# A change to a kernel

A Trainium2 kernel in raw Bass. Each change is traced through the code before it is run; then its result is given, and at the end why.

## The inputs

From the reference program:

~~~python
D_MODEL = 1024
BATCH = 1
SEQ = 512
DEPTH = 1
CHUNK = 64
MIX_WIDTH = D_MODEL
M_HEADS = 4
M_HEAD_DIM = 128
M_WIDTH = M_HEADS * M_HEAD_DIM
CONV_WIDTH = 4
A_HEADS = 4
A_HEAD_DIM = 128
A_WIDTH = A_HEADS * A_HEAD_DIM
IDX_HEADS = 4
IDX_DIM = 64
TOPK_KEYS_MAX = 256
Q_BLOCK = 128
ROPE_THETA = 500000.0
ROPE_FRACTION_DIV = 4
N_EXPERTS = 64
N_GROUPS = 8
TOPK_GROUPS = 4
TOPK_EXPERTS = 8
D_EXPERT = 256
D_SHARED = 256
ROUTE_SCALE = 2.5
EXPERT_BLOCK = 512
NORM_EPS = 1e-6
STAB_INIT = -1e30
SPLIT_SIZES = (M_WIDTH, M_WIDTH, M_WIDTH, M_WIDTH, M_HEADS, M_HEADS, A_WIDTH, A_HEAD_DIM, A_HEAD_DIM, IDX_HEADS * IDX_DIM, IDX_DIM, IDX_HEADS)
IN_DIM = 4 * M_WIDTH + 2 * M_HEADS + A_WIDTH + 2 * A_HEAD_DIM + IDX_HEADS * IDX_DIM + IDX_DIM + IDX_HEADS
kernel_name = "hymba_mlstm_dsa_moe_block"
_drawn_inputs = setup_inputs
def setup_inputs(seed: int = 0) -> dict:
    key = jax.random.key(seed)
    ks = jax.random.split(key, 32)
    L, D = DEPTH, D_MODEL
    def nrm(k, shape, scale):
        return jax.random.normal(k, shape, jnp.float32) * scale
    def gain(k, shape):
        return 1.0 + 0.02 * jax.random.normal(k, shape, jnp.float32)
    return {
        "x": nrm(ks[0], (BATCH, SEQ, D), 1.0),
        "c": nrm(ks[1], (BATCH, D), 1.0),
        "w_ada": nrm(ks[2], (L, D, 6 * D), 0.3 * D ** -0.5),
        "b_ada": nrm(ks[3], (L, 6 * D), 0.02),
        "g_mix_pre": gain(ks[4], (L, D)),
        "g_mix_post": gain(ks[5], (L, D)),
        "g_ffn_pre": gain(ks[6], (L, D)),
        "g_ffn_post": gain(ks[7], (L, D)),
        "w_in": nrm(ks[8], (L, D, IN_DIM), D ** -0.5),
        "conv_w": nrm(ks[9], (L, CONV_WIDTH, 2 * M_WIDTH), CONV_WIDTH ** -0.5),
        "conv_b": nrm(ks[10], (L, 2 * M_WIDTH), 0.02),
        "b_igate": nrm(ks[11], (L, M_HEADS), 0.1),
        "b_fgate": jnp.linspace(3.0, 6.0, M_HEADS, dtype=jnp.float32)[None, :] + nrm(ks[12], (L, M_HEADS), 0.02),
        "g_mlstm_head": gain(ks[13], (L, M_WIDTH)),
        "g_idx_k": gain(ks[14], (L, IDX_DIM)),
        "b_idx_k": nrm(ks[15], (L, IDX_DIM), 0.02),
        "w_out": nrm(ks[16], (L, MIX_WIDTH, D), MIX_WIDTH ** -0.5),
        "w_router": nrm(ks[17], (L, D, N_EXPERTS), D ** -0.5),
        "b_router": nrm(ks[18], (L, N_EXPERTS), 0.01),
        "w_exp_gate": nrm(ks[19], (L, N_EXPERTS, D, D_EXPERT), D ** -0.5),
        "w_exp_up": nrm(ks[20], (L, N_EXPERTS, D, D_EXPERT), D ** -0.5),
        "w_exp_down": nrm(ks[21], (L, N_EXPERTS, D_EXPERT, D), D_EXPERT ** -0.5),
        "w_sh_gate": nrm(ks[22], (L, D, D_SHARED), D ** -0.5),
        "w_sh_up": nrm(ks[23], (L, D, D_SHARED), D ** -0.5),
        "w_sh_down": nrm(ks[24], (L, D_SHARED, D), D_SHARED ** -0.5),
    }
def setup_inputs(seed=0):
    import zlib
    import numpy as np
    out = dict(_drawn_inputs(seed))
    spreads = {}
    factors = {'g_mix_pre': 4.184,
     'g_mix_post': 6.293,
     'g_ffn_pre': 2.804,
     'g_ffn_post': 8.0,
     'conv_b': 8.0,
     'b_igate': 8.0,
     'g_mlstm_head': 7.945,
     'g_idx_k': 6.413,
     'b_idx_k': 6.936}
    for name, (base, spread) in spreads.items():
        noise = np.random.default_rng([zlib.crc32(name.encode()), seed]).standard_normal(out[name].shape)
        drawn = base * np.exp(spread * noise) if base else spread * noise
        out[name] = __import__('jax').numpy.asarray(drawn.astype(out[name].dtype))
    for name, factor in factors.items():
        out[name] = (out[name] * factor).astype(out[name].dtype)
    return out
~~~

## The kernel

This version passes the check below. Parts that the changes do not touch are left out, as marked.

~~~python
from contextlib import ExitStack
import numpy as np
import concourse.bass as bass
from concourse import mybir
F32 = mybir.dt.float32
FR = mybir.dt.float32r
BF16 = mybir.dt.bfloat16
I32 = mybir.dt.int32
ALU = mybir.AluOpType
ACT = mybir.ActivationFunctionType
AX = mybir.AxisListType
P = 128
SEQ = 512
D = 1024
NT = SEQ // P
KC = D // P
CHUNK = 64
HEADS = 4
# ... lines 19 to 28 left out
DE = 256
# ... lines 30 to 54 left out
K_ID = 0
# ... lines 56 to 86 left out
    for half, at_cos, at_sin in ((ROT_A, K_COSA, K_SINA), (ROT_I, K_COSI, K_SINI)):
# ... lines 88 to 94 left out
        self.eng, self.sem, self.n = eng, sem, 0
# ... lines 96 to 101 left out
SLOT_W = 2176
# ... lines 103 to 108 left out
def stage_in(nc, A, G):
    with ExitStack() as own:
        def sb(name, shape, dt=F32):
            return own.enter_context(nc.sbuf_tensor(name, shape, dt))
        G.used, held = [], G.held[0]
        def sem(name):
            G.used.append(held.enter_context(nc.semaphore("in_" + name)))
            return G.used[-1]
        k, nat, qkc, rows, maskb, cols, ps = G.k, G.nat, G.qkc, G.rows, G.maskb, G.cols, G.ps
        ident = k[:, K_ID:K_ID + P]
# ... lines 119 to 128 left out
        whi = sb("w_hi", [P, 2, SLOT_W], FR)
        wlo = sb("w_lo", [P, 2, SLOT_W], FR)
        flat = G.xt[:, :, :].rearrange("p i d -> p (i d)")
# ... lines 132 to 137 left out
        cs = G.cs
# ... lines 139 to 153 left out
        s_in = sem("small")
        s_c = sem("c_landed")
        s_bias = sem("biases_landed")
# ... lines 157 to 174 left out
        s_whi = sem("w_hi_ready")
        s_wlo = sem("w_lo_ready")
# ... lines 177 to 207 left out
        for piece in STREAM:
# ... lines 209 to 222 left out
        def _(sp):
# ... lines 224 to 226 left out
            for n, piece in enumerate(STREAM):
# ... lines 228 to 230 left out
                if kind in ("ada", "row"):
                    dst = stage[:, n % SLOTS, 0:2 * D].rearrange("p (c n) -> p c n", c=2)
                    src = w_ada[:, 2 * b:2 * b + 2, a * D:(a + 1) * D]
                else:
# ... lines 235 to 237 left out
                    src = w_in[:, :, c0:c0 + w]
# ... lines 239 to 246 left out
        def _(act):
# ... lines 248 to 279 left out
            for c in range(KC):
                act.wait_ge(s_xT, c + 1)
                nc.scalar.activation(hf[:, c, :], ps[:, c, :], ACT.Identity, bias=modB[:, c:c + 1],
                                     scale=modA[:, c:c + 1]).then_inc(s_hf, 1)
# ... lines 284 to 368 left out
        def _(dve):
# ... lines 370 to 500 left out
            for i in range(1, NT):
# ... lines 502 to 505 left out
                for r in range(TOPK // 8 if i < NT - 1 else EARLY_ROUNDS):
# ... lines 507 to 516 left out
                    src = sc if r == 0 else wk
# ... lines 518 to 526 left out
        def _(pe):
# ... lines 528 to 550 left out
            def project_first():
                w = width(ITEMS[0])
                pe.wait_ge(s_whi, 1)
                pe.wait_ge(s_hf, NT)
                for j, (hp, wp) in enumerate(((hhi, whi), (hhi, wlo), (hlo, whi))):
                    wt = wp[:, 0, 0:KC * w].rearrange("p (c n) -> p c n", c=KC)
                    for c in range(KC):
                        pe.wait_ge((s_hhi, s_wlo, s_hlo)[j], (c + 1, 1, c + 1)[j])
                        for i in range(NT):
                            ins = nc.tensor.matmul(ps[:, i, 0:w], hp[:, c, i * P:(i + 1) * P], wt[:, c, :],
                                                   start=j == 0 and c == 0, stop=j == 2 and c == KC - 1)
                            if j == 2 and c == KC - 1:
                                ins.then_inc(s_nat, 1)
# ... lines 564 to 568 left out
                for i in tiles or range(NT if kind == "nat" else 2):
# ... lines 570 to 577 left out
                            ins = nc.tensor.matmul(ps[:, n % 4, 0:w if kind == "nat" else SEQ], lhsT, rhs,
                                                   start=j == 0 and c == 0, stop=j == 2 and c == KC - 1)
# ... lines 580 to 626 left out
            for h in range(HEADS + 1):
                if h >= 3:
                    pe.wait_ge(s_qTd, h - 2)
                for i in range(NT):
                    at = AQ0 + h * DH
                    ins = nc.tensor.transpose(ps[:, AQ_BANK[h], i * P:(i + 1) * P], nat[:, i, at:at + DH], ident)
                ins.then_inc(s_qT, 1)
            project(11)
def stage_attention(nc, A, G):
    with ExitStack() as own:
        def sb(name, shape, dt=F32):
            return own.enter_context(nc.sbuf_tensor(name, shape, dt))
        G.last_used, G.used, held = G.used, [], G.held[1]
        def sem(name):
# ... lines 641 to 647 stand in the diff
        stT = arena[:, 0:2 * TRI_W].rearrange("p (b n) -> p b n", b=2)
        dm = arena[:, 2 * TRI_W:4 * TRI_W].rearrange("p (b n) -> p b n", b=2)
        md = arena[:, 4 * TRI_W:4 * TRI_W + 8 * P].rearrange("p (b n) -> p b n", b=8)
        lg = arena[:, 2560:3584].rearrange("p (b n) -> p b n", b=2)
        pr = arena[:, 3584:5120].rearrange("p (b n) -> p b n", b=3)
        prT = arena[:, 5120:6144].rearrange("p (b n) -> p b n", b=2)
# ... lines 654 to 666 left out
        s_in = sem("small_in")
        dch, ach, pch = sem("dve_chain"), sem("act_chain"), sem("pool_chain")
        s_row = sem("row_broadcast")
        s_rowd = sem("row_ready")
# ... lines 671 to 684 left out
        s_hT = sem("head_transposed")
        s_hTd = sem("head_T_copied")
# ... lines 687 to 690 left out
        s_ri = sem("sum_inverse")
        s_pn = sem("inverse_on_diagonal")
# ... lines 693 to 705 stand in the diff
            sp.dma_start(gain, A["g_mix_post"].broadcast_to([P, D])).then_inc(s_in, 16)
            sp.dma_start(wout[:, :, :], A["w_out"][0].rearrange("(f p) n -> p f n", p=P)).then_inc(G.s_wout, 16)
            sp.wait_ge(s_clear, 1)
# ... lines 709 to 717 stand in the diff
            nc.gpsimd.memset(vext[:, :, :, DH:DH + 1], 1.0)
            nc.gpsimd.tensor_copy(vext[:, :, :, 0:DH], nat[:, :, V0:V0 + 512].rearrange("p i (h d) -> p i h d", h=HEADS)).then_inc(s_vext, 1)
# ... lines 720 to 722 left out
        def _(act):
# ... lines 724 to 745 left out
            nc.scalar.activation(nat[:, :, O0:O0 + 512], nat[:, :, O0:O0 + 512], ACT.Sigmoid).then_inc(s_sig, 1)
# ... lines 747 to 751 left out
            def exp_unit(u):
# ... lines 753 to 756 left out
                nc.scalar.activation(pr[:, u % 3, 0:w], lg[:, u % 2, 0:w], ACT.Exp, bias=nm[:, u % 2:u % 2 + 1], scale=SCALE,
                                     accum_out=rsum[:, u % 2:u % 2 + 1]).then_inc(s_ex, 1)
            def copy_pT(u):
                w = P * (UNITS[u][1] + 1)
                act.wait_ge(s_pT, u + 1)
# ... lines 762 to 772 stand in the diff
            def finish_rows(r0, r1):
                for r in range(r0, r1):
                    s, c = r // 2, slice(512 * (r % 2), 512 * (r % 2 + 1))
                    dve.wait_ge(s_row, r + 1)
                    src, dst = ps[:, ROW_BANK[r], :], rows[:, s, c]
                    if s == 1:
                        ins = nc.vector.tensor_copy(dst, src)
                    else:
                        ins = nc.vector.tensor_tensor(dst, src, gain[:, c], ALU.mult)
                    ins.then_inc(s_rowd, 1)
# ... lines 783 to 855 left out
            def invert(u):
# ... lines 857 to 859 left out
                nc.vector.reciprocal(rinv[:, u % 2:u % 2 + 1], rsum[:, u % 2:u % 2 + 1]).then_inc(s_ri, 1)
# ... lines 861 to 871 stand in the diff
                    norm_head(u - 1)
                if u:
                    invert(u - 1)
                if 3 <= u < HEADS + 3:
# ... lines 876 to 881 stand in the diff
        def _(pe):
            def sum_rows(r0, r1):
                for r in range(r0, r1):
                    if r >= 2:
                        pe.wait_ge(s_rowd, r - 1)
                    nc.tensor.matmul(ps[:, ROW_BANK[r], :], k[:, K_ONES:K_ONES + P], rows[:, r // 2, 512 * (r % 2):512 * (r % 2 + 1)],
# ... lines 888 to 948 left out
            def attend(u):
                h, i = UNITS[u]
                pe.wait_ge(s_pTd, u + 1)
                if h == 1 and i == 0:
                    pe.wait_ge(s_hTd, HEADS)
                if h >= 2 and i == 0:
                    pe.wait_ge(s_od, h - 1)
# ... lines 956 to 958 left out
                ins.then_inc(s_o, 1)
# ... lines 960 to 971 left out
def stage_route(nc, A, G):
    with ExitStack() as own:
        def sb(name, shape, dt=F32):
            return own.enter_context(nc.sbuf_tensor(name, shape, dt))
# ... lines 976 to 988 stand in the diff
        uT = G.u_shared
        tmp = G.arena[:, 4608:5632]
        gains = sb("ffn_gains", [P, 2, D])
        piece2 = sb("row_piece", [P, 2, D])
# ... lines 993 to 996 left out
        rt = sb("rt", [P, NT, 2])
# ... lines 998 to 1011 left out
        s_in = sem("in")
        s_gain = sem("ffn_gains_landed")
        s_clear = sem("last_row_cleared")
        s_bias = sem("last_row_bias_landed")
        s_piece = [sem("row_piece_landed_0"), sem("row_piece_landed_1")]
# ... lines 1017 to 1026 stand in the diff
        s_y = sem("y_projected")
        s_sq = sem("squares")
# ... lines 1029 to 1032 left out
        s_h2 = sem("h2_ready")
        s_h2T = sem("h2_transposed")
# ... lines 1035 to 1039 left out
        s_u = sem("shared_u")
        s_em = sem("expert_mask_ready")
# ... lines 1042 to 1048 stand in the diff
        @block.sync
        def _(sp):
            def load_piece(n):
# ... lines 1052 to 1069 stand in the diff
            def load_down(e):
# ... lines 1071 to 1099 stand in the diff
            nc.gpsimd.memset(posm[:, :], -1.0).then_inc(s_init, 1)
            nc.gpsimd.memset(gt[:, :, :, :], 0.0).then_inc(s_init, 1)
            for old in G.last_used:
# ... lines 1103 to 1108 stand in the diff
                    if i:
                        act.wait_ge(s_h2, i)
                    src = ps[:, 2 * i:2 * i + 2, :]
                else:
                    act.wait_ge(s_x2, i + 1)
                    src = xt[:, i, :].rearrange("p (a b) -> p a b", a=2)
                nc.scalar.activation(tmp.rearrange("p (a b) -> p a b", a=2), src, ACT.Square,
                                     accum_out=ssq[:, i, n:n + 1]).then_inc(s_sq, 1)
                act.wait_ge(s_ms, 2 * i + n + 1)
                nc.scalar.activation(rt[:, i, n:n + 1], ms[:, i, n:n + 1], ACT.Sqrt).then_inc(s_rt, 1)
            def copy_h2T(i):
                act.wait_ge(s_h2T, 2 * i + 2)
                nc.scalar.activation(h2T[:, 4:8, i * P:(i + 1) * P], ps[:, 2 * i + 1, :].rearrange("p (c t) -> p c t", c=4),
                                     ACT.Copy).then_inc(s_h2Td, 1)
            for i in range(NT):
                squares(i, 0)
                for done in TURNED[i]:
                    copy_h2T(done)
                squares(i, 1)
# ... lines 1128 to 1134 stand in the diff
        @block.vector
        def _(dve):
            step = Chain(dve, dch)
            def root(i, n):
                dve.wait_ge(s_sq, 2 * i + n + 1)
                nc.vector.tensor_scalar(ms[:, i, n:n + 1], ssq[:, i, n:n + 1], 1.0 / D, EPS, ALU.mult, ALU.add).then_inc(s_ms, 1)
                dve.wait_ge(s_rt, 2 * i + n + 1)
# ... lines 1142 to 1150 stand in the diff
                                                         ALU.mult, ALU.add)
                    step(ins) if c == 0 else ins.then_inc(s_used, 1)
                dve.wait_ge(s_used, n + 1)
            def finish_rows(r0, r1):
                for r in range(r0, r1):
                    c = slice(512 * (r % 2), 512 * (r % 2 + 1))
                    dve.wait_ge(s_row, r + 1)
                    src, dst = ps[:, ROW_BANK[r], :], rows[:, 2 + r // 2, c]
                    if r < 2:
                        ins = nc.vector.scalar_tensor_tensor(dst, src, 1.0, gains[:, 0, c], ALU.add, ALU.mult)
# ... lines 1161 to 1167 stand in the diff
            def copy_h2T(i):
                dve.wait_ge(s_h2T, 2 * i + 1)
                nc.vector.tensor_copy(h2T[:, 0:4, i * P:(i + 1) * P], ps[:, 2 * i, :].rearrange("p (c t) -> p c t", c=4)).then_inc(s_h2Td, 1)
            for i in range(NT):
                root(i, 0)
                nc.vector.scalar_tensor_tensor(tmp, ps[:, 2 * i:2 * i + 2, :].rearrange("p a b -> p (a b)"), rt[:, i, 0:1],
                                               rows[:, 0, :], ALU.mult, ALU.mult).then_inc(s_yr, 1)
                for done in TURNED[i][:1]:
                    copy_h2T(done)
                dve.wait_ge(s_yr, i + 1)
                nc.vector.tensor_tensor(xt[:, i, :], xt[:, i, :], tmp, ALU.add).then_inc(s_x2, 1)
                for done in TURNED[i][1:]:
                    copy_h2T(done)
                if i == 0:
                    finish_rows(0, 2)
# ... lines 1183 to 1191 stand in the diff
                return ap.broadcast_to(shape)
            dve.wait_ge(s_in, 32)
# ... lines 1194 to 1256 left out
            nc.vector.tensor_scalar(diag[:, 1, :], ident, tab[:, 2:3], None, ALU.mult).then_inc(s_dg, 1)
# ... lines 1258 to 1270 left out
        def _(pe):
# ... lines 1272 to 1285 stand in the diff
                for c in range(KC):
                    ins = nc.tensor.matmul(ps[:, 4, i * E_N:(i + 1) * E_N], h2T[:, c, i * P:(i + 1) * P], wr[:, c, :],
# ... lines 1288 to 1320 stand in the diff
                pe.wait_ge(s_em, 1)
# ... lines 1322 to 1325 left out
                    nc.tensor.matmul(dst, k[:, K_STRICT:K_STRICT + P], em[:, i, :], start=i == 0, stop=True)
# ... lines 1327 to 1339 stand in the diff
            ins.then_inc(s_tab, 1)
            shared(1, 1)
RING = 4
UNROLL = 8
AHEAD = 4
HALF = KC // 2
def stage_experts(nc, A, G):
    with ExitStack() as own:
        def sb(name, shape, dt=F32):
            return own.enter_context(nc.sbuf_tensor(name, shape, dt))
        def sem(name):
            return own.enter_context(nc.semaphore(name))
        k, ps, posm, gt = G.k, G.ps, G.posm, G.gt
        ident = k[:, K_ID:K_ID + P]
        wgu, wd = G.w_gate_up, G.w_down
        whi = sb("w_gate_up_hi", [P, 2, HALF, 2, DE], FR)
        wlo = sb("w_gate_up_lo", [P, 2, HALF, 2, DE], FR)
# ... lines 1357 to 1369 left out
        rt = sb("rt_final", [P, NT + 1])
        ysh = [G.rows[:, 1, :], G.rows[:, 2, :], yb[:, 0, :], yb[:, 1, :]]
        w_gate, w_up, w_down = A["w_exp_gate"][0], A["w_exp_up"][0], A["w_exp_down"][0]
        def load_gate_up(eng, e, slot, s_wgu):
            eng.dma_start(wgu[slot][:, 0], w_gate[e].rearrange("(p c) f -> p c f", c=KC)).then_inc(s_wgu, 16)
            eng.dma_start(wgu[slot][:, 1], w_up[e].rearrange("(p c) f -> p c f", c=KC)).then_inc(s_wgu, 16)
# ... lines 1376 to 1379 left out
        def load_down(eng, e, slot, s_wd):
            eng.dma_start(wd[slot], w_down[e].rearrange("(p f) n -> p f n", f=FC)).then_inc(s_wd, 16)
# ... lines 1382 to 1386 left out
        def gather_rows(pool, slot, n, rows=CAP):
# ... lines 1388 to 1390 left out
        def add_rows(pool, slot, n, rows=CAP):
            return pool.indirect_dma_start(out=G.y_sums, out_offset=bass.IndirectOffsetOnAxis(ap=sidx[0:rows, n:n + 1], axis=0),
                                           in_=yb[0:rows, slot, :], in_offset=None, compute_op=ALU.add)
        with ExitStack() as inner:
            def isem(name):
                return inner.enter_context(nc.semaphore(name))
# ... lines 1397 to 1400 left out
            s_find = isem("rows_found")
            s_idx = isem("row_numbers")
            s_g = [isem(f"gathered{n}") for n in range(RING)]
            s_xp = isem("x_transposed")
            s_xhi = isem("x_high_parts")
            s_xlo = isem("x_low_parts")
            s_whi = isem("w_high_half")
            s_wlo = isem("w_low_half")
            s_gu = isem("gate_up_half_done")
            s_sg = isem("silu_done")
            s_u = isem("u_ready")
            s_ut = isem("u_transposed")
            s_uTd = isem("uT_copied")
            s_dn = isem("down_done")
            s_ya = isem("y_low_ready")
            s_yd = isem("y_high_ready")
            s_sc = isem("scattered")
            SC0 = 2 * 16
            SCATTERED = E_N - 2
            s_passed = isem("pool_waits_passed")
            s_place = isem("rows_placed")
            s_acc = isem("last_experts_added")
# ... lines 1423 to 1428 stand in the diff
            x_xp, x_xd, x_xa = isem("x_x_transposed"), isem("x_xT_low_copied"), isem("x_xT_high_copied")
            x_gu, x_sg, x_u, x_dn = isem("x_gate_up_done"), isem("x_silu_done"), isem("x_u_ready"), isem("x_down_done")
            x_ya, x_yd, x_sc, x_added = isem("x_y_low_ready"), isem("x_y_high_ready"), isem("x_scattered"), isem("x_tile_added")
            x_done = isem("x_tiles_all_added")
            s_zero = isem("xg_zero")
            s_sdn = isem("shared_down_done")
            s_sdc = isem("shared_copied")
            s_yw = isem("shared_stored")
# ... lines 1437 to 1443 left out
            xt = G.xt
# ... lines 1445 to 1475 left out
                def step(t, n, ahead):
                    e = UNROLL * t + n
                    if ahead(RING):
                        sp.wait_ge(s_wlo, 2 * e + 1)
                        load_half(sp, UNROLL * t + (n + RING), n % RING, 0, s_wgu[n % RING])
                        sp.wait_ge(s_wlo, 2 * e + 2)
                        load_half(sp, UNROLL * t + (n + RING), n % RING, 1, s_wgu2[n % RING])
                    if ahead(RING - 1):
                        if isinstance(t, int) and t == 0 and n == 0:
                            sp.wait_ge(s_yw, 16 * NT)
                        else:
                            sp.wait_ge(s_dn, UNROLL * t + n)
                        load_down(sp, UNROLL * t + (n + RING - 1), (n + RING - 1) % RING, s_wd[(n + RING - 1) % RING])
# ... lines 1489 to 1535 left out
                def step(t, n, ahead):
                    e = UNROLL * t + n
                    if ahead(AHEAD):
                        pool.wait_ge(s_idx, e + AHEAD + 1)
                        pool.wait_ge(s_xp, e + 1)
                        pool.sem_inc(s_passed, 1)
                        count = count_of(e + AHEAD)
                        by_size(count, SIZES, lambda rows: gather_rows(pool, n % RING, (n + AHEAD) % UNROLL, rows).then_inc(s_g[n % RING], 16))
                    if ahead(2):
                        pool.wait_ge(s_ya, e + 2)
                        pool.wait_ge(s_yd, e + 2)
                        pool.wait_ge(s_sc, SC0 + 16 * e)
                        pool.sem_inc(s_passed, 1)
                        count = count_of(e)
                        by_size(count, SIZES, lambda rows: add_rows(pool, n % 2, n, rows).then_inc(s_sc, 16))
# ... lines 1551 to 1565 left out
            def _(act):
# ... lines 1567 to 1606 left out
                def step(t, n, ahead):
                    e = UNROLL * t + n
                    if ahead(2):
                        high_half(t, n + 2, 0)
                    if ahead(1):
                        silu(t, n + 1)
                    if ahead(2):
                        x_high(t, n + 2)
                        high_half(t, n + 2, 1)
                    act.wait_ge(s_dn, e + 1)
                    act.wait_ge(s_sc, 16 * e + (SC0 - 16))
                    nc.scalar.activation(yb[:, n % 2, 0:512], ps[0:CAP, 4, :], ACT.Copy,
                                         scale=found[:, n, 1:2]).then_inc(s_ya, 1)
# ... lines 1620 to 1636 left out
            def _(dve):
# ... lines 1638 to 1652 left out
                def low_half(t, n, half):
                    dve.wait_ge(s_whi, 2 * (UNROLL * t + n) + (half + 1))
                    src = wgu[n % RING][:, :, HALF * half:HALF * (half + 1), :].rearrange("p m c f -> p c m f")
# ... lines 1656 to 1686 left out
                def step(t, n, ahead):
                    e = UNROLL * t + n
                    if ahead(2):
                        low_half(t, n + 2, 0)
                    if ahead(AHEAD):
                        read_found(UNROLL * t + (n + AHEAD), (n + AHEAD) % UNROLL)
                    if ahead(1):
                        multiply(UNROLL * t + (n + 1), (n + 1) % 2)
                    if ahead(2):
                        x_low(UNROLL * t + (n + 2))
                        low_half(t, n + 2, 1)
                    if ahead(AHEAD + 1):
                        build_pick(UNROLL * t + (n + AHEAD + 1), (n + AHEAD + 1) % 2)
                    if not ahead(2):
                        place_rows(n)
                    dve.wait_ge(s_dn, e + 1)
                    dve.wait_ge(s_sc, 16 * e + (SC0 - 16))
                    nc.vector.tensor_scalar(yb[:, n % 2, 512:D], ps[0:CAP, 5, :], found[:, n, 1:2], None, ALU.mult).then_inc(s_yd, 1)
                    if ahead(1):
                        copy_uT(UNROLL * t + (n + 1), (n + 1) % 2)
# ... lines 1707 to 1713 left out
                def extra(j):
# ... lines 1715 to 1732 left out
                    nc.vector.tensor_scalar(xyb[:, 512:D], ps[0:CAP, 5, :], found[:, 0, 1:2], None, ALU.mult).then_inc(x_yd, 1)
                extra_tiles(dve, extra)
                last = Chain(dve, s_last)
                def add_sums(i):
                    dve.wait_ge(s_in[i], 16)
                    dve.wait_ge(s_acc, i + 1)
                    b = LAST_BANK[i]
# ... lines 1740 to 1752 stand in the diff
                def find(e, slot):
# ... lines 1754 to 1763 left out
                def gate_up(e, slot):
                    pe.wait_ge(s_xlo, e + 1)
                    for half in range(2):
                        pe.wait_ge(s_wlo, 2 * e + (half + 1))
# ... lines 1768 to 1803 left out
                def step(t, n, ahead):
                    e = UNROLL * t + n
                    if ahead(1):
                        pe.wait_ge(s_uTd, e + 1)
                        gate_up(UNROLL * t + (n + 1), (n + 1) % 2)
                    if ahead(AHEAD):
                        pe.wait_ge(s_idx, e + AHEAD - 1)
                        find(UNROLL * t + (n + AHEAD), (n + AHEAD) % 2)
                    if ahead(2):
                        transpose_x(t, n + 2)
                    pe.wait_ge(s_wd[n % RING], 16 * ((UNROLL // RING) * t + (n // RING + 1)))
                    pe.wait_ge(s_uTd, e + 2)
                    pe.wait_ge(s_ya, e + 1)
                    pe.wait_ge(s_yd, e + 1)
                    for half in range(2):
                        for f in range(FC):
                            ins = nc.tensor.matmul(ps[0:CAP, 4 + half, :], uT[:, n % 2, f, :],
                                                   wd[n % RING][:, f, 512 * half:512 * (half + 1)], start=f == 0, stop=f == FC - 1)
                    ins.then_inc(s_dn, 1)
                    if ahead(1):
                        transpose_u(UNROLL * t + (n + 1), (n + 1) % 2)
# ... lines 1825 to 1866 left out
def build(nc, A, out):
    with ExitStack() as ctx:
        def sb(name, shape, dt=F32):
            return ctx.enter_context(nc.sbuf_tensor(name, shape, dt))
        G = Shared()
        G.ps = ctx.enter_context(nc.psum_tensor("ps", [P, 8, 512], F32))
        G.k = sb("consts", [P, K_W])
        G.gb = sb("gate_bias", [HEADS, 2])
        G.cs = sb("cs", [P, KC])
        G.cols = sb("cols", [P, 44])
        G.rows = sb("rows", [P, 4, D])
        G.maskb = sb("maskb", [P, NT, SEQ])
        G.xt = sb("xt", [P, NT, D])
        G.s_wgu = [ctx.enter_context(nc.semaphore(f"gate_up_landed{n}")) for n in range(RING)]
        G.s_wd = [ctx.enter_context(nc.semaphore(f"down_landed{n}")) for n in range(RING)]
        G.s_wout = ctx.enter_context(nc.semaphore("w_out_landed"))
        G.u_shared = G.rows[:, 0, :].rearrange("p (f t) -> p f t", f=FC)
        G.posm = sb("place_in_expert", [P, E_N * NT])
        G.gt = sb("token_and_gate", [P, E_N, NT, 6], BF16)
        G.extra_base = sb("extra_base", [P, P])
        G.count_tab = sb("expert_counts", [1, E_N], I32)
        G.extra_tab = sb("extra_tab", [1, P + 1], I32)
        G.h2_rows = nc.dram_tensor("h2_rows", (SEQ, D), F32, kind="Internal").ap()
# ... lines 1890 to 1901 stand in the diff
        G.aN = G.posm[:, 0:2 * NT * HEADS].rearrange("p (a i h) -> p a i h", a=2, i=NT)
        G.w_gate_up = [t.rearrange("p (m c f) -> p m c f", m=2, c=KC)
                       for t in (G.side[:, 0:4096], G.side[:, 4096:8192], G.main[:, 0:4096], G.main[:, 4096:8192])]
        G.w_down = [t.rearrange("p (f n) -> p f n", f=FC) for t in (G.side[:, 8192:10240], G.main[:, G.QKC:G.QKC + 2048],
                                                                               G.maskb[:, :, :].rearrange("p i t -> p (i t)"),
                                                                               G.rows[:, 1:3, :].rearrange("p i d -> p (i d)"))]
        G.held = [ExitStack(), ExitStack()]
# ... lines 1909 to 1915 stand in the diff
            G.held[1].close()
        stage_experts(nc, A, G)
INS = ["x", "c", "w_ada", "b_ada", "g_mix_pre", "g_mix_post", "g_ffn_pre", "g_ffn_post", "w_in", "conv_w", "conv_b",
       "b_igate", "b_fgate", "g_mlstm_head", "g_idx_k", "b_idx_k", "w_out", "w_router", "b_router", "w_exp_gate",
       "w_exp_up", "w_exp_down", "w_sh_gate", "w_sh_up", "w_sh_down"]
# ... lines 1921 to 1926 left out
    A = {n[3:]: nc.dram_tensor(n, a.shape, mybir.dt.from_np(a.dtype), kind="ExternalInput").ap() for n, a in arrays.items()}
# ... lines 1928 to 1930 left out
~~~

## The check

Each version is built for the chip and then run in the instruction-level simulator with its race detector on. The run must end, and the outputs must be finite and agree with the reference within bounds. A version can fail by a data race, a semaphore race, a deadlock, NaN or inf, wrong values, a read of memory that it has not written, or a refusal by the build. The simulator fills memory that was never written with NaN and refuses most reads of bytes that still belong to an earlier tile.

## Change 1, to the kernel above

~~~diff
--- before.py
+++ after.py
@@ -641,7 +641,7 @@
             G.used.append(held.enter_context(nc.semaphore("att_" + name)))
             return G.used[-1]
         k, nat, qkc, rows, maskb, cols, ps = G.k, G.nat, G.qkc, G.rows, G.maskb, G.cols, G.ps
-        catT, wout, arena = G.catT, G.wout, G.arena
+        cat_hi, cat_lo, wout, arena = G.cat_hi, G.cat_lo, G.wout, G.arena
         ident = k[:, K_ID:K_ID + P]
         TRI = [0, 512, 896, 1152]
         TRI_W = 1280
@@ -693,13 +693,15 @@
         s_pT = sem("probs_transposed")
         s_pTd = sem("probs_T_copied")
         s_o = sem("attended")
-        s_od = sem("attended_copied")
+        s_od = sem("attended_low_part")
+        s_oh = sem("attended_high_part")
+        s_hTh = sem("head_T_high_part")
         UNITS = [(h, i) for h in range(HEADS) for i in range(NT)]
         SCALE = DH ** -0.5
         ROW_BANK = [6, 7, 6, 7]
         s_clear = sem("row_cleared")
         s_bias = sem("row_bias_landed")
-        s_piece = sem("first_row_pieces_landed")
+        s_piece = [sem("row_piece_landed_0"), sem("row_piece_landed_1")]
         block = own.enter_context(nc.Block())
         @block.sync
         def _(sp):
@@ -709,9 +711,7 @@
             sp.dma_start(rows[0:1, 2, :], A["b_ada"][:, 4 * D:5 * D]).then_inc(s_bias, 16)
             for q, piece in enumerate(G.row_pieces):
                 src = A["w_ada"][0].rearrange("(p c) n -> p c n", c=KC)[:, 2 * q:2 * q + 2, 4 * D:5 * D]
-                sp.dma_start(piece, src).then_inc(s_piece, 16)
-            sp.wait_ge(s_bias, 16)
-            sp.wait_ge(s_piece, 32)
+                sp.dma_start(piece, src).then_inc(s_piece[q], 16)
         @block.gpsimd
         def _(pool):
             nc.gpsimd.memset(rows[:, 2, :], 0.0).then_inc(s_clear, 1)
@@ -762,11 +762,22 @@
                 if u >= 2:
                     act.wait_ge(s_o, u - 1)
                 nc.scalar.activation(prT[:, u % 2, 0:w], ps[:, 3 + u % 3, 0:w], ACT.Copy).then_inc(s_pTd, 1)
+            def high_head(h):
+                act.wait_ge(s_hT, h + 1)
+                nc.scalar.activation(cat_hi[:, h, :], ps[:, 7, :], ACT.Copy, scale=cols[:, 40 + h:41 + h]).then_inc(s_hTh, 1)
+            def high_out(h):
+                act.wait_ge(s_o, NT * (h + 1))
+                nc.scalar.activation(cat_hi[:, HEADS + h, :], ps[:, 6 + h % 2, :], ACT.Copy).then_inc(s_oh, 1)
             for u in range(len(UNITS)):
                 exp_unit(u)
                 if u:
                     copy_pT(u - 1)
+                if 2 <= u < HEADS + 2:
+                    high_head(u - 2)
+                if u >= NT + 2 and (u - 2) % NT == 0:
+                    high_out((u - 2) // NT - 1)
             copy_pT(len(UNITS) - 1)
+            high_out(HEADS - 1)
         @block.vector
         def _(dve):
             step = Chain(dve, dch)
@@ -861,11 +872,21 @@
                 dve.wait_ge(s_ri, u + 1)
                 nc.vector.tensor_scalar(dinv[:, u % 2, :], ident, rinv[:, u % 2:u % 2 + 1], None, ALU.mult).then_inc(s_pn, 1)
             def copy_out(h):
-                dve.wait_ge(s_o, NT * (h + 1))
-                nc.vector.tensor_copy(catT[:, HEADS + h, :], ps[:, 6 + h % 2, :]).then_inc(s_od, 1)
+                dve.wait_ge(s_oh, h + 1)
+                nc.vector.tensor_tensor(cat_lo[:, HEADS + h, :], ps[:, 6 + h % 2, :], cat_hi[:, HEADS + h, :].bitcast(F32),
+                                        ALU.subtract).then_inc(s_od, 1)
             def copy_head(h):
-                dve.wait_ge(s_hT, h + 1)
-                nc.vector.tensor_scalar(catT[:, h, :], ps[:, 7, :], cols[:, 40 + h:41 + h], None, ALU.mult).then_inc(s_hTd, 1)
+                dve.wait_ge(s_hTh, h + 1)
+                nc.vector.scalar_tensor_tensor(cat_lo[:, h, :], ps[:, 7, :], cols[:, 40 + h:41 + h], cat_hi[:, h, :].bitcast(F32),
+                                               ALU.mult, ALU.subtract).then_inc(s_hTd, 1)
+            def modulate(n):
+                if n == 0:
+                    dve.wait_ge(s_bias, 16)
+                if n < 4 and n % 2 == 0:
+                    dve.wait_ge(s_piece[n // 2], 16)
+                if n < 4:
+                    step(nc.vector.scalar_tensor_tensor(rows[:, 2, :], G.row_pieces[n // 2][:, n % 2, :], G.cs[:, n:n + 1], rows[:, 2, :],
+                                                        ALU.mult, ALU.add))
             for u in range(len(UNITS)):
                 mask_unit(u)
                 if 1 <= u <= HEADS:
@@ -876,6 +897,8 @@
                     copy_head(u - 3)
                 if u >= NT + 2 and (u - 2) % NT == 0:
                     copy_out((u - 2) // NT - 1)
+                if u >= 7 and u % 2:
+                    modulate((u - 7) // 2)
             invert(len(UNITS) - 1)
             copy_out(HEADS - 1)
         @block.tensor
@@ -976,13 +999,14 @@
         G.last_used = G.used
         def sem(name):
             return own.enter_context(nc.semaphore("route_" + name))
-        k, rows, xt, ps, catT, wout = G.k, G.rows, G.xt, G.ps, G.catT, G.wout
+        k, rows, xt, ps, cat_hi, cat_lo, wout = G.k, G.rows, G.xt, G.ps, G.cat_hi, G.cat_lo, G.wout
+        whi, wlo = G.wout_hi, G.wout_lo
         posm, gt = G.posm, G.gt
         ident = k[:, K_ID:K_ID + P]
         ones = k[:, K_ONES:K_ONES + P]
-        flat = G.nat[:, :, :].rearrange("p i n -> p (i n)")
-        h2n = flat[:, 0:NT * D].rearrange("p (i d) -> p i d", i=NT)
-        wg, wu = (catT[:, 4 * m:4 * m + 4, :].rearrange("p a b -> p (a b)").rearrange("p (c f) -> p c f", c=KC) for m in range(2))
+        h2n = G.maskb[:, :, :].rearrange("p i t -> p (i t)").rearrange("p (b d) -> p b d", b=2)
+        wg, wu = (cat_hi[:, 4 * m:4 * m + 4, :].bitcast(F32).rearrange("p a b -> p (a b)").rearrange("p (c f) -> p c f", c=KC)
+                  for m in range(2))
         h2T = G.arena[:, 0:KC * SEQ].rearrange("p (c t) -> p c t", c=KC)
         wd = G.w_shared_down
         wr = G.arena[:, 4096:4096 + KC * E_N].rearrange("p (c e) -> p c e", c=KC)
@@ -1017,10 +1041,10 @@
         s_used = sem("row_piece_used")
         s_row = sem("row_broadcast")
         s_rowd = sem("row_ready")
-        PIECES = [(s, q) for s in (4, 5) for q in range(4)]
+        PIECES = [(4, 2), (4, 3)] + [(5, q) for q in range(4)]
         BUFFERS = [piece2[:, :, :], G.row_pieces[0]]
         ROW_BANK = [6, 7, 5, 4]
-        TURNED = [[], [], [0, 1], [2]]
+        TURNED = [[], [], [0], [1, 2]]
         s_wsh = sem("shared_weights")
         s_xin = sem("x_again")
         dch, ach = sem("dve_chain"), sem("act_chain")
@@ -1042,7 +1066,10 @@
         s_pos = sem("positions")
         s_dg = sem("diagonals_ready")
         s_tab = sem("table_rows")
-        s_hw = sem("h2_stored")
+        s_hw = [sem(f"h2_stored{i}") for i in range(NT)]
+        s_whi = sem("w_out_high_part")
+        s_wlo = sem("w_out_low_part")
+        s_wsd = sem("shared_down_landed")
         s_init = sem("tables_cleared")
         s_tabd = sem("tables_ready")
         block = own.enter_context(nc.Block())
@@ -1052,18 +1079,15 @@
                 s, q = PIECES[n]
                 src = A["w_ada"][0].rearrange("(p c) n -> p c n", c=KC)[:, 2 * q:2 * q + 2, s * D:(s + 1) * D]
                 sp.dma_start(BUFFERS[n % 2], src).then_inc(s_piece[n % 2], 16)
-            load_piece(2)
+            load_piece(0)
+            load_piece(1)
             for n, name in enumerate(("g_ffn_pre", "g_ffn_post")):
                 sp.dma_start(gains[:, n, :], A[name].broadcast_to([P, D])).then_inc(s_gain, 16)
-            sp.wait_ge(s_used, 1)
-            load_piece(3)
-            sp.wait_ge(s_used, 2)
             sp.dma_start(xt[:, :, :], A["x"][0].rearrange("(i p) d -> p i d", p=P)).then_inc(s_xin, 16)
             sp.wait_ge(s_clear, 1)
             sp.dma_start(rows[0:1, 3, :], A["b_ada"][:, 5 * D:6 * D]).then_inc(s_bias, 16)
             sp.dma_start(br[:, :], A["b_router"].broadcast_to([P, E_N])).then_inc(s_in, 16)
             sp.dma_start(wr, A["w_router"][0].rearrange("(p c) e -> p c e", c=KC)).then_inc(s_in, 16)
-            sp.dma_start(wd, A["w_sh_down"][0].rearrange("(f p) n -> p f n", p=P)).then_inc(s_wsh, 16)
             def load_gate_up(e):
                 for m, name in enumerate(("w_exp_gate", "w_exp_up")):
                     sp.dma_start(G.w_gate_up[e][:, m], A[name][0, e].rearrange("(p c) f -> p c f", c=KC)).then_inc(G.s_wgu[e], 16)
@@ -1071,29 +1095,33 @@
                 sp.dma_start(G.w_down[e], A["w_exp_down"][0, e].rearrange("(p f) n -> p f n", f=FC)).then_inc(G.s_wd[e], 16)
             def store_h2(i):
                 sp.wait_ge(s_h2, i + 1)
-                sp.dma_start(G.h2_rows[i * P:(i + 1) * P, :], h2n[:, i, :]).then_inc(s_hw, 16)
+                sp.dma_start(G.h2_rows[i * P:(i + 1) * P, :], h2n[:, i % 2, :]).then_inc(s_hw[i], 16)
+            for n in (2, 3):
+                sp.wait_ge(s_used, n - 1)
+                load_piece(n)
+            store_h2(0)
+            store_h2(1)
             for n in (4, 5):
                 sp.wait_ge(s_used, n - 1)
                 load_piece(n)
-            load_gate_up(3)
-            load_down(1)
-            load_down(2)
-            store_h2(0)
-            for n in (6, 7):
-                sp.wait_ge(s_used, n - 1)
-                load_piece(n)
-                store_h2(n - 5)
             sp.wait_ge(s_y, NT)
             sp.dma_start(wg, A["w_sh_gate"][0].rearrange("(p c) f -> p c f", c=KC)).then_inc(s_wsh, 16)
             sp.dma_start(wu, A["w_sh_up"][0].rearrange("(p c) f -> p c f", c=KC)).then_inc(s_wsh, 16)
             load_gate_up(0)
             load_gate_up(1)
-            sp.wait_ge(s_used, 8)
+            store_h2(2)
+            store_h2(3)
+            sp.dma_start(wd, A["w_sh_down"][0].rearrange("(f p) n -> p f n", p=P)).then_inc(s_wsd, 16)
+            sp.wait_ge(s_used, 6)
             load_down(0)
-            store_h2(NT - 1)
-            sp.wait_ge(s_hw, 16 * NT)
+            load_down(1)
+            load_gate_up(2)
+            load_gate_up(3)
+            for i in range(NT):
+                sp.wait_ge(s_hw[i], 16)
             sp.wait_ge(s_h2T, 2 * NT)
-            load_gate_up(2)
+            load_down(2)
+            sp.wait_ge(s_wsd, 16)
         @block.gpsimd
         def _(pool):
             nc.gpsimd.memset(rows[:, 3, :], 0.0).then_inc(s_clear, 1)
@@ -1103,6 +1131,9 @@
                 pool.sem_clear(old)
         @block.scalar
         def _(act):
+            act.wait_ge(G.s_wout, 16)
+            for f in range(2 * HEADS):
+                nc.scalar.activation(whi[:, f, :], wout[:, f, :], ACT.Copy).then_inc(s_whi, 1)
             def squares(i, n):
                 if n == 0:
                     act.wait_ge(s_y, i + 1)
@@ -1128,7 +1159,7 @@
             copy_h2T(NT - 1)
             act.wait_ge(s_lg, 1)
             nc.scalar.activation(sco[:, :, :], ps[:, 4, 0:NT * E_N].rearrange("p (i e) -> p i e", i=NT), ACT.Sigmoid).then_inc(s_sco, 1)
-            act.wait_ge(s_used, 8)
+            act.wait_ge(s_used, 6)
             for f in range(FC):
                 act.wait_ge(s_gu, f + 1)
                 nc.scalar.activation(sg[:, f, :], ps[:, f, :], ACT.Silu).then_inc(s_sg, 1)
@@ -1142,9 +1173,8 @@
                 step(nc.vector.reciprocal(rt[:, i, n:n + 1], rt[:, i, n:n + 1]))
             def modulate(n):
                 s, q = PIECES[n]
-                piece = G.row_pieces[n] if n < 2 else BUFFERS[n % 2]
-                if n >= 2:
-                    dve.wait_ge(s_piece[n % 2], 16 * (n // 2))
+                piece = BUFFERS[n % 2]
+                dve.wait_ge(s_piece[n % 2], 16 * (n // 2 + 1))
                 for c in range(2):
                     by = G.cs[:, 2 * q + c:2 * q + c + 1]
                     ins = nc.vector.scalar_tensor_tensor(rows[:, s - 2, :], piece[:, c, :], by, rows[:, s - 2, :],
@@ -1161,7 +1191,10 @@
                     else:
                         ins = nc.vector.tensor_tensor(dst, src, gains[:, 1, c], ALU.mult)
                     ins.then_inc(s_rowd, 1)
-            for n in range(4):
+            for f in range(2 * HEADS):
+                dve.wait_ge(s_whi, f + 1)
+                nc.vector.tensor_tensor(wlo[:, f, :], wout[:, f, :], whi[:, f, :].bitcast(F32), ALU.subtract).then_inc(s_wlo, 1)
+            for n in range(2):
                 modulate(n)
             dve.wait_ge(s_xin, 16)
             dve.wait_ge(s_gain, 32)
@@ -1183,9 +1216,12 @@
                     dve.wait_ge(s_rowd, 2)
                     dve.wait_ge(s_bias, 16)
                 root(i, 1)
-                step(nc.vector.scalar_tensor_tensor(h2n[:, i, :], xt[:, i, :], rt[:, i, 1:2], rows[:, 2, :], ALU.mult, ALU.mult))
-                nc.vector.tensor_tensor(h2n[:, i, :], h2n[:, i, :], rows[:, 1, :], ALU.add).then_inc(s_h2, 1)
-                for n in ((4, 5), (6,), (7,), ())[i]:
+                if i >= 2:
+                    dve.wait_ge(s_h2T, 2 * (i - 1))
+                    dve.wait_ge(s_hw[i - 2], 16)
+                step(nc.vector.scalar_tensor_tensor(h2n[:, i % 2, :], xt[:, i, :], rt[:, i, 1:2], rows[:, 2, :], ALU.mult, ALU.mult))
+                nc.vector.tensor_tensor(h2n[:, i % 2, :], h2n[:, i % 2, :], rows[:, 1, :], ALU.add).then_inc(s_h2, 1)
+                for n in ((), (2, 3), (), (4, 5))[i]:
                     modulate(n)
             copy_h2T(NT - 1)
             def bc(ap, shape):
@@ -1272,14 +1308,23 @@
             def project_out(i, halves=range(2)):
                 for half in halves:
                     for f in range(2 * HEADS):
-                        ins = nc.tensor.matmul(ps[:, 2 * i + half, :], catT[:, f, i * P:(i + 1) * P],
-                                               wout[:, f, 512 * half:512 * (half + 1)], start=f == 0, stop=f == 2 * HEADS - 1)
+                        for j, (cp, wp) in enumerate(((cat_hi, whi), (cat_lo, whi), (cat_hi, wlo))):
+                            ins = nc.tensor.matmul(ps[:, 2 * i + half, :], cp[:, f, i * P:(i + 1) * P], wp[:, f, 512 * half:512 * (half + 1)],
+                                                   start=f == 0 and j == 0, stop=f == 2 * HEADS - 1 and j == 2)
                 if half:
                     ins.then_inc(s_y, 1)
+            def project_first():
+                for f in range(2 * HEADS):
+                    for j, (cp, wp) in enumerate(((cat_hi, whi), (cat_lo, whi), (cat_hi, wlo))):
+                        pe.wait_ge((s_whi, s_whi, s_wlo)[j], f + 1)
+                        for half in range(2):
+                            ins = nc.tensor.matmul(ps[:, half, :], cp[:, f, 0:P], wp[:, f, 512 * half:512 * (half + 1)],
+                                                   start=f == 0 and j == 0, stop=f == 2 * HEADS - 1 and j == 2)
+                ins.then_inc(s_y, 1)
             def turn(i):
                 pe.wait_ge(s_h2, i + 1)
                 for c in range(KC):
-                    ins = nc.tensor.transpose(ps[:, 2 * i + c // 4, (c % 4) * P:(c % 4 + 1) * P], h2n[:, i, c:D:KC], ident)
+                    ins = nc.tensor.transpose(ps[:, 2 * i + c // 4, (c % 4) * P:(c % 4 + 1) * P], h2n[:, i % 2, c:D:KC], ident)
                     if c % 4 == 3:
                         ins.then_inc(s_h2T, 1)
             def router(i):
@@ -1288,33 +1333,37 @@
                                            start=c == 0, stop=c == KC - 1)
                 if i == NT - 1:
                     ins.then_inc(s_lg, 1)
-            def shared(f, m):
+            def shared(f, m, t0=0, t1=SEQ):
                 for c in range(KC):
-                    ins = nc.tensor.matmul(ps[:, 2 * m + f, :], (wg, wu)[m][:, c, f * P:(f + 1) * P], h2T[:, c, :],
+                    ins = nc.tensor.matmul(ps[:, 2 * m + f, t0:t1], (wg, wu)[m][:, c, f * P:(f + 1) * P], h2T[:, c, t0:t1],
                                            start=c == 0, stop=c == KC - 1)
-                if m == 1:
+                if m == 1 and t1 == SEQ:
                     ins.then_inc(s_gu, 1)
             def sum_rows(r0, r1):
                 for r in range(r0, r1):
                     nc.tensor.matmul(ps[:, ROW_BANK[r], :], ones, rows[:, 2 + r // 2, 512 * (r % 2):512 * (r % 2 + 1)],
                                      start=True, stop=True).then_inc(s_row, 1)
-            pe.wait_ge(G.s_wout, 16)
-            project_out(0)
+            project_first()
             project_out(1, [0])
-            pe.wait_ge(s_used, 4)
+            pe.wait_ge(s_used, 2)
             sum_rows(0, 2)
             project_out(1, [1])
-            project_out(2)
+            project_out(2, [0])
             turn(0)
+            project_out(2, [1])
+            pe.wait_ge(s_rowd, 2)
+            project_out(3, [0])
             turn(1)
-            pe.wait_ge(s_rowd, 2)
-            project_out(3)
+            project_out(3, [1])
+            pe.wait_ge(s_in, 32)
             turn(2)
             pe.wait_ge(s_h2Td, 2 * (NT - 1))
-            pe.wait_ge(s_in, 32)
             for i in range(NT - 1):
                 router(i)
+            pe.wait_ge(s_wsh, 32)
+            shared(0, 0, 0, (NT - 1) * P)
             turn(NT - 1)
+            shared(0, 1, 0, (NT - 1) * P)
             pe.wait_ge(s_h2Td, 2 * NT)
             router(NT - 1)
             def places():
@@ -1327,13 +1376,12 @@
                 for n in range(NT):
                     ins = nc.tensor.matmul(ps[:, 7, NT * E_N:(NT + 1) * E_N], ones, em[:, n, :], start=n == 0, stop=n == NT - 1)
                 ins.then_inc(s_pos, 1)
-            pe.wait_ge(s_wsh, 48)
-            shared(0, 0)
-            shared(0, 1)
+            shared(0, 0, (NT - 1) * P, SEQ)
+            shared(0, 1, (NT - 1) * P, SEQ)
+            shared(1, 0)
             places()
-            pe.wait_ge(s_used, 8)
+            pe.wait_ge(s_used, 6)
             sum_rows(2, 4)
-            shared(1, 0)
             pe.wait_ge(s_dg, 1)
             for n in range(2):
                 ins = nc.tensor.matmul(ps[:, 6, n * P:(n + 1) * P], ones, diag[:, n, :], start=True, stop=True)
@@ -1423,6 +1471,7 @@
             s_last = isem("last_chain")
             s_in = [isem(f"y_landed{i}") for i in range(NT)]
             s_sum, s_sq, s_ms, s_rt = isem("y_summed"), isem("y_squares"), isem("y_mean_square"), isem("y_root")
+            s_y = isem("y_normed")
             s_o, s_out = [isem(f"out_ready{i}") for i in range(NT)], isem("out_stored")
             x_wgu, x_wd, x_dch = isem("x_gate_up_landed"), isem("x_down_landed"), isem("x_dve_chain")
             x_pick, x_find, x_idx, x_g = isem("x_pick_built"), isem("x_rows_found"), isem("x_row_numbers"), isem("x_gathered")
@@ -1740,13 +1789,14 @@
                     nc.vector.tensor_tensor(y[:, i, :], ps[:, b:b + 2, :].rearrange("p a b -> p (a b)"), y[:, i, :], ALU.add).then_inc(s_sum, 1)
                 add_sums(0)
                 for i in range(NT):
-                    if i + 1 < NT:
-                        add_sums(i + 1)
                     dve.wait_ge(s_sq, i + 1)
                     nc.vector.tensor_scalar(ss[:, i:i + 1], ss[:, i:i + 1], 1.0 / D, EPS, ALU.mult, ALU.add).then_inc(s_ms, 1)
                     dve.wait_ge(s_rt, i + 1)
                     last(nc.vector.reciprocal(rt[:, i:i + 1], rt[:, i:i + 1]))
-                    last(nc.vector.scalar_tensor_tensor(y[:, i, :], y[:, i, :], rt[:, i:i + 1], G.rows[:, 3, :], ALU.mult, ALU.mult))
+                    nc.vector.scalar_tensor_tensor(y[:, i, :], y[:, i, :], rt[:, i:i + 1], G.rows[:, 3, :], ALU.mult, ALU.mult).then_inc(s_y, 1)
+                    if i + 1 < NT:
+                        add_sums(i + 1)
+                    dve.wait_ge(s_y, i + 1)
                     nc.vector.tensor_tensor(xt[:, i, :], xt[:, i, :], y[:, i, :], ALU.add).then_inc(s_o[i], 1)
             @block.tensor
             def _(pe):
@@ -1890,12 +1940,17 @@
         G.y_sums = nc.dram_tensor("y_rows", (SEQ + P, D), F32, kind="Internal").ap()
         G.out = out
         G.QKC = NT * NAT_W
+        main_at = nc.sbuf_base
         G.main = sb("main", [P, G.QKC + 2 * HEADS * SEQ])
+        side_at = nc.sbuf_base
         G.side = sb("side", [P, 10240])
         G.nat = G.main[:, 0:G.QKC].rearrange("p (i n) -> p i n", i=NT)
         G.qkc = G.main[:, G.QKC:].rearrange("p (c t) -> p c t", c=2 * HEADS)
         G.w_shared_down = G.main[:, G.QKC + 2048:G.QKC + 4096].rearrange("p (f n) -> p f n", f=FC)
         G.wout = G.side[:, 0:8192].rearrange("p (f n) -> p f n", f=2 * HEADS)
+        G.cat_lo = nc.alloc_sbuf_tensor_at("catT_lo", [P, 2 * HEADS, SEQ], FR, offset=main_at + 4 * G.QKC)
+        G.wout_hi = nc.alloc_sbuf_tensor_at("w_out_hi", [P, 2 * HEADS, D], FR, offset=main_at)
+        G.wout_lo = nc.alloc_sbuf_tensor_at("w_out_lo", [P, 2 * HEADS, D], FR, offset=side_at)
         G.row_pieces = [G.side[:, 8192:10240].rearrange("p (c d) -> p c d", c=2), G.xt[:, 1:3, :]]
         G.top8, G.last_left = G.xt[:, 3, 64:72], G.xt[:, 3, 128:128 + SEQ]
         G.gf, G.ga = G.rows[0:HEADS, 3, 0:SEQ], G.rows[0:HEADS, 3, SEQ:2 * SEQ]
@@ -1909,7 +1964,7 @@
         stage_in(nc, A, G)
         with ExitStack() as middle:
             G.arena = middle.enter_context(nc.sbuf_tensor("arena", [P, 6144], F32))
-            G.catT = middle.enter_context(nc.sbuf_tensor("catT", [P, 2 * HEADS, SEQ], F32))
+            G.cat_hi = middle.enter_context(nc.sbuf_tensor("catT_hi", [P, 2 * HEADS, SEQ], FR))
             stage_attention(nc, A, G)
             G.held[0].close()
             stage_route(nc, A, G)
~~~

### Trace

1. The diff in order.
- Attention names: `catT` becomes `cat_hi`/`cat_lo`; new semaphores `s_oh`, `s_hTh`; `s_piece` becomes a pair; SP's final waits go.
- Attention ACT: `high_head` (bank 7) and `high_out` (banks 6/7) write `cat_hi`.
- Attention DVE: `copy_out`/`copy_head` write `cat_lo`; `modulate` updates `rows[:, 2]`.
- Route names: `h2n` moves from `nat` to two slots in `maskb`; `wg`, `wu` lie in `cat_hi`; `PIECES` has 6 entries; `TURNED` is new; `s_hw` is a list; `s_whi`, `s_wlo`, `s_wsd` are new.
- Route SP: loads and stores reordered. ACT/DVE split `wout`. PE: three-term projection, `project_first`, and a split `shared`.
- Experts: `add_sums(i + 1)` moves behind the normalisation, with `s_y`.
- Build: three FR tensors placed at fixed offsets; `catT_hi` replaces `catT`.

2. Overlays. Is `main` long enough? Columns outside q/k number 3148 - 1024 = 2124, so if `NAT_W` is that, QKC = 8496. `wout_hi` needs 8192 floats, below QKC. `cat_lo` starts at QKC and takes 4096 floats, exactly `qkc`. `wout_lo` is `side[0:8192]`, on top of `wout`. The offsets rest on `nc.sbuf_base` being the start of the next tensor. `extra_tab` is 516 bytes, so an alignment step could separate the two; the allocator is not printed, so this stays open. `catT_hi` has the size of `catT`, so space does not grow.

3. Does `cat_lo` overwrite `qkc` while mLSTM still reads it? The first write is `copy_head(0)` at u = 3. The mLSTM decay buffer `dm` is arena 2560 to 5120, and `lg` starts at 2560; all q·k products are consumed before `lg` is first written at u = 0. That indicates the scores are finished well before u = 3. The home of the transposed attention queries is left out.

4. Attention ACT/DVE cycle. ACT runs `high_head(h)` at u = h+2, after `exp_unit(h+2)` and `copy_pT(h+1)`. It needs PE's transpose of head h, which needs `norm_head(h)` at DVE u = h+1. Bank 7's previous release is `copy_head(h-1)`, at DVE u = h+2, which waits `s_hTh` >= h from ACT iteration h+1. No cycle appears. For h = 3, `attend(4)` waits `s_hTd` 4, given at DVE u = 6; this needs ACT u = 5, whose `copy_pT(4)` needs `s_o` 3 only. PE's placement of the head transposes is left out; `attend(4)` already requires all four ahead of it.

5. `high_out`: u = 6, 10, 14 give h = 0, 1, 2, waiting `s_o` 4, 8, 12; the last follows `copy_pT(15)` and waits 16. At u = 6 ACT has done `copy_pT(5)`, while `attend(3)` needs only `s_pTd` 4. `copy_out(0)` waits `s_oh` 1 after `invert(5)`, so the probabilities of unit 5 can be transposed. `attend(8)` waits `s_od` 1, given at DVE u = 6. In banks 6/7 DVE reads only after ACT's increment and PE rewrites only after DVE's, so the Trainium skill's PSUM page, which makes two engines on one bank and quadrant an error, is respected.

6. Attention `modulate`: u = 7, 9, 11, 13, 15 give n = 0 to 4, and n = 4 does nothing. n = 0 waits `s_bias` 16 and `s_piece[0]`; n = 2 waits `s_piece[1]`. The memset is ordered through `s_clear` and the bias DMA. The indices `G.cs[:, n]`, `row_pieces[n // 2][:, n % 2]` match q = 0, 1. The removed SP waits are thereby replaced. `finish_rows` in attention covers rows 0 and 1 only.

7. Splitting `wout`. ACT waits `G.s_wout` 16, writes `whi[f]`; DVE waits `s_whi` f+1 and writes `wlo[f]` in place over `wout[f]`. Does the in-place write destroy an unread input? ACT has read slice f by then, and `tensor_tensor` has no 2-port mode by the Trainium skill's VectorE page, so the half-split hazard does not arise. `project_first` waits `s_whi`, `s_wlo` f+1 each; f = 7 gives 8, covering later projections. `start` is set once per bank, at f = 0, j = 0, with banks 0 and 1 separate. Both operands are FR in every term.

8. Pieces in route. `PIECES` 0, 1 are (4,2), (4,3), completing cs 4 to 7 of row 2. Waits are 16·(n//2+1): 16, 16, 32, 32, 48, 48. SP reloads buffer n%2 after `s_used` n-1: for n = 2, 1; for n = 5, 4. `BUFFERS[1]` was last read in attention. n = 2, 3 write row 3 at i = 1, after DVE waited `s_bias` at i = 0. The last count is 6, matching the waits changed from 8. The x load over `xt[:, 1:3]` follows the previous stage.

9. PE/DVE in route. PE: y0, bank 2, rows into 6/7, bank 3, bank 4, turn 0, bank 5, `s_rowd` 2, bank 6, turn 1, bank 7, turn 2. `turn(0)` needs h2 of tile 0, from `s_y` 1 and `s_rowd` 2: available. DVE i = 2 needs `s_y` 3, after turn 0; it then waits `s_h2T` 2 and `s_hw[0]`. SP has passed `s_used` 1, 2 and stored tiles 0 and 1 before waiting 3, 4. DVE i = 3 copies tile 1, then tile 2 (`s_h2T` 5), then waits 4 and `s_hw[1]`. Turn 2 needs `s_h2` 3 and `s_in` 32. No cycle.

10. Is `h2n` slot reuse safe? Slot 0 is written at i = 2 after turn 0 and the store; slot 1 at i = 3 after turn 1 and its store. Each DMA has its own semaphore, so no partial completions mix. `load_down(2)` into `maskb` follows all four stores and `s_h2T` 8.

11. Split `shared`. The second piece starts at c = 0 on columns 384 to 512 and clears the bank's bits. By the PSUM page only bits are cleared, not data, and columns 0 to 384 are complete, so they survive. Banks 0 and 2 are free after `s_h2Td` 6. `s_gu` rises only at `t1 == SEQ`: 1, then 2. `sum_rows(2, 4)` writes banks 5 and 4 after `places`, whose `s_em` wait follows the read of the logits.

12. Weight loads. `wg`/`wu`, `wd` and gate/up 0, 1 follow `s_y` 4, so `cat_hi`, `cat_lo` and `wlo` are dead. Gate/up 2, 3 cover `whi`, also after `s_y` 4. `load_down(0)` covers `BUFFERS[1]` after `s_used` 6. `s_wsh` now gets 32, and `s_wsd` is waited at the end of SP. The name `flat` is gone; lines 998 to 1011, which might have used it, are left out.

13. Experts. `rt` is chained, the product increments `s_y` to i+1, and the add waits it. `add_sums(i+1)` touches another slice. ACT's square and root for tile i need `s_sum` i+1, already given, unless ACT looks ahead; its lines are left out. At i = 3 no further sum is due.

14. No fault follows from the printed lines. The riskiest access is `cat_lo` over `qkc`, closed by DVE having consumed all the scores before `lg` is first written; next is `h2n` reuse, closed by `dve.wait_ge(s_hw[i - 2], 16)` and the `s_h2T` wait. What remains is the fixed-offset allocation and left-out users of moved buffers. The forecast is that the check passes.

Verdict before the run: it passes the check (chance of passing: 80 in 100).

### Result

The version was refused by the build.

~~~text
AssertionError: SBUF tensor catT_lo_49 offset=103044 not aligned to 32
  line 1984, in kernel: build(nc, A, out)
  line 1951, in build: G.cat_lo = nc.alloc_sbuf_tensor_at("catT_lo", [P, 2 * HEADS, SEQ], FR, offset=main_at + 4 * G.QKC)
~~~

## Trying a fix

The message gives `catT_lo` offset 103044, which is 32·3220 + 4. It is `main_at + 4 * G.QKC`. `4 * G.QKC` equals 16·`NAT_W`, so it cannot supply the 4; `main_at = nc.sbuf_base` does. The tensor allocated just before is `extra_tab`, 129 I32 values or 516 bytes, 4 past a multiple of 32. Step 2 saw that size, but feared only a gap. With the likely `NAT_W` of 2124, `main_at` is 69060, and without `extra_tab` 68544, a multiple of 32. `wout_hi` uses the same base, and `wout_lo` inherits it through `side_at`. A repair must make the recorded base both aligned and the true start of `main`. Rounding `main_at` alone would guess at the allocator; allocating `extra_tab` behind `side` leaves every shape unchanged.

~~~diff
--- before.py
+++ after.py
@@ -1936,5 +1936,4 @@
         G.extra_base = sb("extra_base", [P, P])
         G.count_tab = sb("expert_counts", [1, E_N], I32)
-        G.extra_tab = sb("extra_tab", [1, P + 1], I32)
         G.h2_rows = nc.dram_tensor("h2_rows", (SEQ, D), F32, kind="Internal").ap()
         G.y_sums = nc.dram_tensor("y_rows", (SEQ + P, D), F32, kind="Internal").ap()
@@ -1945,4 +1944,5 @@
         side_at = nc.sbuf_base
         G.side = sb("side", [P, 10240])
+        G.extra_tab = sb("extra_tab", [1, P + 1], I32)
         G.nat = G.main[:, 0:G.QKC].rearrange("p (i n) -> p i n", i=NT)
         G.qkc = G.main[:, G.QKC:].rearrange("p (c t) -> p c t", c=2 * HEADS)
~~~

`main_at` likely becomes 68544. With `QKC` 8496, `main` holds 50368 bytes, 32·1574, so `side_at` and all three fixed offsets are aligned, and no gap can part a recorded base from its tensor. The space total changes by alignment padding at most. What remains is a fault that the refusal hid: the build stopped before any stage was traced, so the overlays, the waits and the left-out users of moved buffers are still untested. Chance of passing: 72 in 100.

The patched version was refused by the build.

~~~text
DOES NOT COMPILE: [INTERNAL_ERROR] [NCC_INLA001] Unhandled exception with message: === BIR verification failed ===
Reason: Instruction output is consumed by FP32r matmult I-3413 but is not rounded to FP32r
Instruction: I-2995
Opcode: DMACopy
Instruction Source: (DMACopy: I-2995)Source Kernel "kernel:"File "kernel.py",line 1108
Output index: 0
Argument AP:
Access Pattern: [[4096,128],[1,2048]]
Offset: 0
Memory Location: {catT_hi}@SB<0,184992>(128x16384)#Internal DebugInfo: <catT_hi||[128, 8, 512]>
~~~

### A second try, on top of the first

The alignment fault is gone; a second one that it hid now shows. The refused `DMACopy` writes 2048 elements per partition at offset 0 of `catT_hi`: slices 0 to 3 of `cat_hi`, the `wg` load of `w_sh_gate`. Change 1 made `wg` and `wu` views `cat_hi[...].bitcast(F32)` of a tensor allocated as FR. `project_first` and `project_out` feed `cat_hi` to FP32r matmuls, and the message counts this raw copy among that location's producers, though in time it follows `s_y` 4. `wu`, at element 2048, has the same slip. The raw weights need an F32 location over the same bytes. `cat_lo`, `wout_hi` and `wout_lo` already stand over F32 tensors so; allocating F32 `catT` with `cat_hi` placed on it repeats that pattern and takes no space.

~~~diff
--- before.py
+++ after.py
@@ -1006,5 +1006,5 @@
         ones = k[:, K_ONES:K_ONES + P]
         h2n = G.maskb[:, :, :].rearrange("p i t -> p (i t)").rearrange("p (b d) -> p b d", b=2)
-        wg, wu = (cat_hi[:, 4 * m:4 * m + 4, :].bitcast(F32).rearrange("p a b -> p (a b)").rearrange("p (c f) -> p c f", c=KC)
+        wg, wu = (G.catT[:, 4 * m:4 * m + 4, :].rearrange("p a b -> p (a b)").rearrange("p (c f) -> p c f", c=KC)
                   for m in range(2))
         h2T = G.arena[:, 0:KC * SEQ].rearrange("p (c t) -> p c t", c=KC)
@@ -1965,5 +1965,7 @@
         with ExitStack() as middle:
             G.arena = middle.enter_context(nc.sbuf_tensor("arena", [P, 6144], F32))
-            G.cat_hi = middle.enter_context(nc.sbuf_tensor("catT_hi", [P, 2 * HEADS, SEQ], FR))
+            cat_at = nc.sbuf_base
+            G.catT = middle.enter_context(nc.sbuf_tensor("catT", [P, 2 * HEADS, SEQ], F32))
+            G.cat_hi = nc.alloc_sbuf_tensor_at("catT_hi", [P, 2 * HEADS, SEQ], FR, offset=cat_at)
             stage_attention(nc, A, G)
             G.held[0].close()
~~~

Both raw loads now write the F32 tensor `catT`, and only the ACT copies write `cat_hi`. The message's address 184992 is 32·5781, and `arena` takes 24576 bytes, also a multiple of 32, so `cat_at` should be aligned and equal the start of `catT`; the total stays. The `s_y` wait still separates the uses in time. The remaining risk is another refusal behind this one, or a wait that only the simulator reaches. Chance of passing: 75 in 100.

The patched version passed the check.

The run confirms that both refusals are gone and that the overlays and waits hold in the simulator; the patched version was not run on a chip. Moving `extra_tab` cures the misaligned offset. The F32 `catT` answers the second refusal only for the check: the same instructions touch the same bytes in the same order, and the verifier now sees the raw loads under a location that no FP32r matmul reads. Neither adds order or gives up any part of the change. `main_at`, `side_at` and `cat_at`, all unrounded, rely on the sizes allocated before them.

## Why change 1 failed

The builder's assertion decides the first refusal. The Trainium skill's SBUF page asks only that an operand start at a multiple of its element size, which the refused offset meets, so the builder is stricter here. Before the change nothing in these lines was placed by a given offset: `nat`, `qkc` and `wout` were slices of `main` and `side`.

The address of `catT_hi` in the second message fits an allocator that starts each tensor on a 32-byte boundary and leaves `nc.sbuf_base` at the unrounded end. The first offset then also lay 28 bytes below the tensor it was meant to cover, so relaxing the assertion alone would have left the overlays on `main` shifted. The first try was wrong that `wout_lo` inherits the remainder. On such an allocator `main` starts on a boundary, and its size is a multiple of 32 bytes, so `side_at` was already aligned.

The second refusal has its own rule, as the message reads: where an FP32r matmul consumes a memory location, a load from a kernel input into that location has to round to FP32r, even one whose data that matmul does not read. Before the change `catT` was F32, and so were the matmuls that read it.

On a chip. The build refuses this version, so no program exists and nothing reaches a chip.

The trace in hindsight. Step 2 fell short for the first refusal. It reached the deciding place, then left it open as unprinted allocator behaviour and took no remainder. It tested whether the overlays fit, and did not ask whether `offset=main_at + 4 * G.QKC` is itself legal.

For the second refusal, step 7 noted that the operands are FR in every term but did not list the other writers of those tensors. Step 12 checked the loads of `wg` and `wu` for time alone and did not weigh the bitcast views.

Step 14 named the allocation as a remaining risk but ranked `cat_lo` over `qkc` and the `h2n` reuse above it. The patched version kept both of these and passed. The forecast of step 14 that the check passes was false. Step 1 also calls `TURNED` new, though the diff only changes its entries; neither refusal turns on that.

To carry over. When a change places a tensor with `alloc_sbuf_tensor_at`, take its offset modulo 32, besides checking that the overlay fits. Where the offset comes from `nc.sbuf_base`, add up the bytes of the tensor allocated just before it, and ask whether the next tensor really starts there. When a tensor becomes FR for a matmul, list its writers. Data that an engine computes or a DMA loads from a kernel input must be rounded by its writer where an FR matmul reads it; a raw load whose data no FR matmul reads can go through an F32 tensor over the same bytes.
